# A change to a kernel

A Trainium2 kernel in raw Bass. Each change is traced through the code before it is run; then its result is given, and at the end why.

## The inputs

From the reference program:

~~~python
D_MODEL = 1024
BATCH = 1
SEQ = 256
DEPTH = 2
GRID_W = 64
RMS_EPS = 1e-6
LB_FLOOR = 1e-12
MASK_VALUE = -1e30
A_DK = 128
A_DV = A_DK
A_WIDTH = D_MODEL // 2
A_HEADS = A_WIDTH // A_DK
HGRN_CHUNK = 32
B_DH = 64
B_WIDTH = D_MODEL - A_WIDTH
B_HEADS = B_WIDTH // B_DH
NA_KR = 8
NA_KC = 16
C_CONFIGS = ((128, 1), (512, 4), (2048, 16))
C_GROUPS = len(C_CONFIGS)
C_DH = 64
C_WIDTH = D_MODEL // 2
C_HPG = C_WIDTH // C_DH
ATTN_BLOCK = 128
POOL_WINDOWS = (2, 4, 8, 16)
POOL_CH = D_MODEL - C_WIDTH
POOL_GC = POOL_CH // len(POOL_WINDOWS)
D_FF = ((8 * D_MODEL // 3 + 255) // 256) * 256
FFN_CONV = 3
EVEN_IN = 5 * A_WIDTH + 3 * B_WIDTH
ODD_IN = 3 * C_GROUPS * C_WIDTH + POOL_CH
MIX_W = D_MODEL
N_EVEN = (DEPTH + 1) // 2
N_ODD = DEPTH // 2
kernel_name = 'hybrid_hgrn2_natten_dilated_pool_encoder'
F32 = jnp.float32
_drawn_inputs = setup_inputs
def setup_inputs(seed: int = 0) -> dict:
    key = jax.random.key(seed)
    ks = jax.random.split(key, 20)
    nrm = lambda k, shape, s=1.0: s * jax.random.normal(k, shape, F32)
    return {
        'x': nrm(ks[0], (BATCH, SEQ, D_MODEL)),
        'c': nrm(ks[1], (BATCH, D_MODEL)),
        'ada_w': nrm(ks[2], (DEPTH, D_MODEL, 6 * D_MODEL), 0.5 * D_MODEL ** -0.5),
        'ada_b': nrm(ks[3], (DEPTH, 6 * D_MODEL), 0.02),
        'norm_mix_g': 1.0 + nrm(ks[4], (DEPTH, D_MODEL), 0.1),
        'norm_ffn_g': 1.0 + nrm(ks[5], (DEPTH, D_MODEL), 0.1),
        'even_w_in': nrm(ks[6], (N_EVEN, D_MODEL, EVEN_IN), D_MODEL ** -0.5),
        'even_w_out': nrm(ks[7], (N_EVEN, MIX_W, D_MODEL), MIX_W ** -0.5),
        'hgrn_lb_logits': nrm(ks[8], (N_EVEN, A_WIDTH)),
        'hgrn_norm_g': 1.0 + nrm(ks[9], (N_EVEN, A_DV), 0.1),
        'na_rpb': nrm(ks[10], (N_EVEN, B_HEADS, 2 * NA_KR - 1, 2 * NA_KC - 1), 0.1),
        'odd_w_in': nrm(ks[11], (N_ODD, D_MODEL, ODD_IN), D_MODEL ** -0.5),
        'odd_w_out': nrm(ks[12], (N_ODD, MIX_W, D_MODEL), MIX_W ** -0.5),
        'pool_w': nrm(ks[13], (N_ODD, len(POOL_WINDOWS), POOL_GC, POOL_GC), POOL_GC ** -0.5),
        'pool_scale': 1.0 + nrm(ks[14], (N_ODD, POOL_CH), 0.1),
        'ffn_w_up': nrm(ks[15], (DEPTH, D_MODEL, 2 * D_FF), D_MODEL ** -0.5),
        'ffn_conv_w': nrm(ks[16], (DEPTH, FFN_CONV, D_FF), FFN_CONV ** -0.5),
        'ffn_conv_b': nrm(ks[17], (DEPTH, D_FF), 0.02),
        'ffn_w_down': nrm(ks[18], (DEPTH, D_FF, D_MODEL), D_FF ** -0.5),
        'final_norm_g': 1.0 + nrm(ks[19], (D_MODEL,), 0.1),
    }
def setup_inputs(seed=0):
    import zlib
    import numpy as np
    out = dict(_drawn_inputs(seed))
    spreads = {}
    factors = {'hgrn_norm_g': 3.635, 'na_rpb': 8.0, 'pool_scale': 3.041, 'ffn_conv_b': 8.0}
    for name, (base, spread) in spreads.items():
        noise = np.random.default_rng([zlib.crc32(name.encode()), seed]).standard_normal(out[name].shape)
        drawn = base * np.exp(spread * noise) if base else spread * noise
        out[name] = __import__('jax').numpy.asarray(drawn.astype(out[name].dtype))
    for name, factor in factors.items():
        out[name] = (out[name] * factor).astype(out[name].dtype)
    return out
~~~

## The kernel

This version passes the check below. Parts that the changes do not touch are left out, as marked.

~~~python
from contextlib import ExitStack
import numpy as np
import concourse.bass as bass
from concourse import mybir
ALU = mybir.AluOpType
ACT = mybir.ActivationFunctionType
AX_X = mybir.AxisListType.X
F32 = mybir.dt.float32
F32R = mybir.dt.float32r
I32 = mybir.dt.int32
P = 128
D = 1024
T = 256
# ... lines 14 to 20 left out
GRID_W, NA_KR, NA_KC = 64, 8, 16
NA_HEADS, DH = 8, 64
A_HEADS = 4
# ... lines 24 to 27 left out
UNIT = 2048
RAW = 4
SPLIT = 2
EI, EO, UP0, DN0, OI, OO, UP1, DN1, UNITS = (0, 16, 20, 42, 53, 73, 77, 99, 110)
# ... lines 32 to 40 stand in the diff
C_ID, C_MEAN, C_EPS = 0, 128, 256
C_PICK = C_EPS + 1
C_HMEAN = C_PICK + 63
C_DIST = C_HMEAN + P
# ... lines 45 to 51 stand in the diff
V_NMIX, V_NFFN, V_FIN, V_PSC, V_LB, V_HG, V_CB = 104, 120, 136, 144, 148, 152, 153
V_CW = 197
V_ALL = V_CW + 2 * 3 * FT
NORM_AT = (0, 10, 18, 28)
# ... lines 56 to 58 left out
def shape_constants():
# ... lines 60 to 66 left out
    for t in range(TT):
        query = RES * b + 2 * t + half
        keys = np.concatenate([np.tile(RES * (key % 64) + key // 64, (P, 1)), np.tile(RES * np.arange(64), (P, 2)) + (2 * t + half)[:, None]], 1)
        group = np.concatenate([np.zeros((P, T), int), np.repeat(np.where(half, 2, 1)[:, None], 64, 1),
                                np.repeat(np.where(half, 1, 2)[:, None], 64, 1)], 1)
        off = np.abs(keys - query[:, None])
        window = np.array([w for w, _ in C_CONFIGS])[group]
        dil = np.array([d for _, d in C_CONFIGS])[group]
        ok = (off % dil == 0) & (off <= window // 2 // dil * dil)
        a[:, C_DIST + t * ROW:C_DIST + (t + 1) * ROW] = np.where(ok, off, BIG)
    for h in range(C_HEADS):
        a[:, C_SLOPE + 2 * h] = np.where(half, -slope(2, h), -slope(1, h))
        a[:, C_SLOPE + 2 * h + 1] = np.where(half, -slope(1, h), -slope(2, h))
    c, kc = (p % GRID_W)[:, None], np.arange(GRID_W)[None, :]
# ... lines 81 to 92 stand in the diff
    a[:, C_EPS] = EPS
    a[:, C_PICK + 31] = 1.0
    a[:, C_FLIP:C_FLIP + P] = (p[:, None] // GRID_W == p[None, :] // GRID_W) & (p[:, None] % GRID_W + p[None, :] % GRID_W == GRID_W - 1)
    return a
def encoder(nc, x, c, ada_w, ada_b, norm_mix_g, norm_ffn_g, even_w_in, even_w_out, hgrn_lb_logits, hgrn_norm_g,
            na_rpb, odd_w_in, odd_w_out, pool_w, pool_scale, ffn_w_up, ffn_conv_w, ffn_conv_b, ffn_w_down,
            final_norm_g, consts_in, out):
    with ExitStack() as ctx:
        place = [(nc.sbuf_base + 63) // 64 * 64]
        def at(name, shape, dt, offset):
            return nc.alloc_sbuf_tensor_at(name, shape, dt, offset=offset)
        def sb(name, shape, dt=F32):
# ... lines 105 to 107 left out
            t = at(name, shape, dt, place[0])
            place[0] += (n + 63) // 64 * 64
            return t
        def sem(name):
            return ctx.enter_context(nc.semaphore(name))
# ... lines 113 to 118 left out
        h_at = place[0]
# ... lines 120 to 123 left out
        vecs = sb("vecs", [P, V_ALL])
# ... lines 125 to 128 left out
        lbt = sb("lbt", [P, 6, A_HEADS])
# ... lines 130 to 133 left out
        arena = place[0]
        assert arena + 69 * 1024 <= nc.sbuf_usable_end, (arena, nc.sbuf_usable_end)
        K = 1024
        squared = [at(f"squared{n}", [P, KT, T], F32, arena + first * K) for n, first in enumerate((40, 60, 60, 60, 60))]
        ada_first = [at(f"ada_first{k}", [P, 2048], F32, arena + 8 * k * K)[:] for k in range(5)]
        ada_first += [ada_raw[:].rearrange("p s n -> p (s n)"), mod_acc[:, 2048:4096],
                      work[:].rearrange("p k t -> p (k t)")]
        x_tok = at("x_tok", [P, TT, D], F32, arena + 40 * K)
        rows_a = at("rows_a", [104, P], F32, arena + 48 * K)
        rows_b = at("rows_b", [93, P], F32, arena + 49 * K)
        rows_c = at("rows_c", [3 * FT, 2, P], F32, arena + 50 * K)
        nflip = at("nflip", [P, NA_HEADS, 6, GRID_W], F32, arena + 56 * K)
        ze = at("ze", [P, N_EI, 512], F32, arena)
        nbias = at("nbias", [P, NA_HEADS, 6, GRID_W], F32, arena + 32 * K)
        ns = at("ns", [P, 4, T], F32, arena + 44 * K)
        npt = at("npt", [P, 2, TT * P], F32, arena + 48 * K)
        ntok = at("ntok", [P, 2, P], F32, arena + 50 * K)
# ... lines 151 to 159 stand in the diff
        gated = at("gated", [P, 2, T], F32, arena + 46 * K)
        hid = at("hid", [P, 2, T], F32, arena + 48 * K)
        zo = at("zo", [P, N_OI, 512], F32, arena)
        wrap_hi = at("wrap_hi", [P, KT, 2 * 64], F32R, arena + 40 * K)
        wrap_lo = at("wrap_lo", [P, KT, 2 * 64], F32R, arena + 44 * K)
        cs = at("cs", [P, 4, ROW], F32, arena + 40 * K)
        cpt = at("cpt", [P, 2, ROW], F32, arena + 46 * K)
        ctok = at("ctok", [P, 2, P], F32, arena + 49 * K)
        PADW = T + 16
        pu = at("pu", [P, 4, PADW], F32, arena + 52 * K)
        pw = [at(f"pw{w}", [P, 4, PADW], F32, arena + 52 * K + (n + 1) * 4352) for n, w in enumerate((2, 4, 8))]
        pmean = at("pmean", [P, 4, T], F32, arena + 52 * K)
        y_tok = at("y_tok", [P, TT, D], F32, arena + 52 * K)
        acc = ctx.enter_context(nc.psum_tensor("acc", [P, 2, 512], F32))
        big = ctx.enter_context(nc.psum_tensor("big", [P, 4, 512], F32))
        aux = ctx.enter_context(nc.psum_tensor("aux", [P, 2, 512], F32))
        diag_banks = [aux[:, 0], aux[:, 1], acc[:, 0], acc[:, 1]]
        ident = consts[:, C_ID:C_ID + P]
        mean_w = consts[:, C_MEAN:C_MEAN + P]
        hmean_w = consts[:, C_HMEAN:C_HMEAN + P]
        qT = ze[:, 0:2, :].rearrange("p u n -> p (u n)")
        fT = [ze[:, 2:4, :].rearrange("p u n -> p (u n)"), ze[:, 4:6, :].rearrange("p u n -> p (u n)")]
        gT = ze[:, 8:10, :].rearrange("p u n -> p (u n)")
        s_ident, s_const, s_x, s_rows = sem("s_ident"), sem("s_const"), sem("s_x"), sem("s_rows")
        bias_turned, bias_kept = sem("bias_turned"), sem("bias_kept")
        s_bias, s_poolw, s_out = sem("s_bias"), sem("s_poolw"), sem("s_out")
        first_landed = [sem(f"first_landed{k}") for k in range(KT)]
        w_landed = [sem(f"w_landed{i}") for i in range(RAW)]
        s_hi, s_lo, w_used = sem("s_hi"), sem("s_lo"), sem("w_used")
        ada_landed = [sem(f"ada_landed{i}") for i in range(2)]
        rest_landed = [sem(f"rest_landed{i}") for i in range(2)]
        ada_used, acc_zeroed, mod_summed, mod_ready = sem("ada_used"), sem("acc_zeroed"), sem("mod_summed"), sem("mod_ready")
        rows_turned, vecs_ready, x_turned, x_ready, cact_ready = (
            sem("rows_turned"), sem("vecs_ready"), sem("x_turned"), sem("x_ready"), sem("cact_ready"))
        gain_ready, norm_sq, norm_sum, rstd_ready, norm_mul, h_hi_ready, h_lo_ready = (
            sem("gain_ready"), sem("norm_sq"), sem("norm_sum"), sem("rstd_ready"), sem("norm_mul"), sem("h_hi_ready"),
            sem("h_lo_ready"))
        rms_ready, gla_rms = sem("rms_ready"), sem("gla_rms")
        z_evicted, x_updated, dve_chain = sem("z_evicted"), sem("x_updated"), sem("dve_chain")
        conv_mid, conv_taps, silu_ready, hid_ready, hid_hi_ready, hid_lo_ready = (
            sem("conv_mid"), sem("conv_taps"), sem("silu_ready"), sem("hid_ready"), sem("hid_hi_ready"),
            sem("hid_lo_ready"))
        scored, shifted, exp_done, turned, probs_kept, attended, out_taken, out_turned, out_placed = (
            sem("scored"), sem("shifted"), sem("exp_done"), sem("turned"), sem("probs_kept"), sem("attended"),
            sem("out_taken"), sem("out_turned"), sem("out_placed"))
        wrapped = sem("wrapped")
        lb_diff, lb_exp, lb_ready, gate_act, gates_ready, gla_done, diag_taken, att_copied, att_ready = (
            sem("lb_diff"), sem("lb_exp"), sem("lb_ready"), sem("gate_act"), sem("gates_ready"), sem("gla_done"), sem("diag_taken"),
# ... lines 208 to 213 stand in the diff
        y_ready, y_turned, y_copied = sem("y_ready"), sem("y_turned"), [sem(f"y_copied{t}") for t in range(TT)]
        def stream(eng, first, count, unroll, step):
            trips = count // unroll
            if trips > 1:
                with eng.Fori(0, trips) as i:
                    for j in range(unroll):
                        step(i, first + j)
            elif trips == 1:
                for j in range(unroll):
# ... lines 223 to 250 stand in the diff
            sp.dma_start(consts[:, :C_HMEAN], consts_in[:, :C_HMEAN]).then_inc(s_ident, 16)
            sp.dma_start(x_tok[:], x.rearrange("b (t p) d -> p (b t) d", p=P)).then_inc(s_x, 16)
            sp.dma_start(ada_first[0], ada_w[0, 0:P, 0:2048]).then_inc(first_landed[0], 16)
# ... lines 254 to 266 left out
            def load(i, n, src, halves_of="k"):
# ... lines 268 to 270 left out
                if halves_of == "k":
                    k = src.shape[1]
                    dst = w_raw[:, slot, :].rearrange("p (k n) -> p k n", k=k)
                    for part in (slice(0, k // 2), slice(k // 2, k)):
                        sp.dma_start(dst[:, part, :], src[:, part, :]).then_inc(w_landed[slot], 16)
                else:
                    dst = w_raw[:, slot, :].rearrange("p (k h n) -> p k h n", k=KT, h=2)
                    for h in (0, 1):
                        sp.dma_start(dst[:, :, h, :], src[:, :, h, :]).then_inc(w_landed[slot], 16)
# ... lines 280 to 296 left out
            for rr in (0, 1):
                first = (NA_KR - 1 - 2 - rr) * rpb_rows + NA_KC - 1 - (GRID_W - 1)
                for h in range(NA_HEADS):
                    src = bass.AP(na_rpb.tensor, na_rpb.offset + first + h * (2 * NA_KR - 1) * rpb_rows,
                                  [[1, GRID_W], [rpb_rows, 6], [1, GRID_W]])
                    sp.dma_start(nflip[rr * GRID_W:(rr + 1) * GRID_W, h], src).then_inc(s_bias, 16)
# ... lines 303 to 322 left out
        def _(pool):
            def tile_in(l, k, q, slot, i2, t2):
                pool.wait_ge(ada_used, i2 * 2 + 2 * t2 + slot - 1)
                src = ada_w[l].rearrange("(k p) n -> k p n", p=P)[bass.ds(k, 1), :, q:q + 1024]
                pool.dma_start(ada_raw[:, slot, :], src.rearrange("k p n -> p (k n)")).then_inc(ada_landed[slot], 16)
# ... lines 328 to 338 left out
            def link(ins):
                done[0] += 1
                ins.then_inc(pool_step, 1)
                pool.wait_ge(pool_step, done[0])
# ... lines 343 to 346 left out
            pool.wait_ge(gate_act, 4)
            for d in (0, 1):
                for h in range(A_HEADS):
                    cols = slice(h * T, (h + 1) * T)
                    pool.tensor_scalar(fT[d][:, cols], fT[d][:, cols], lbt[:, 5, h:h + 1], lbt[:, 4, h:h + 1],
                                       ALU.mult, ALU.add)
# ... lines 353 to 369 stand in the diff
            pool.wait_ge(mod_gathered, 3)
            pool.memset(mod_acc[:], 0.0).then_inc(acc_zeroed, 1)
            rest(1, ADA3)
            pool.wait_ge(z_evicted, N_EI + N_OI)
            u = zo[:, 18:20, :].rearrange("p u (g t) -> p (u g) t", g=2)
            link(pool.memset(pu[:], 0.0))
            link(pool.tensor_copy(pu[:, :, 8:8 + T], u))
            s2, s4, s8 = pw
            link(pool.tensor_tensor(s2[:, :, 1:272], pu[:, :, 0:271], pu[:, :, 1:272], ALU.add))
            link(pool.tensor_tensor(s4[:, 1:4, 2:271], s2[:, 1:4, 1:270], s2[:, 1:4, 3:272], ALU.add))
            link(pool.tensor_tensor(s8[:, 2:4, 4:269], s4[:, 2:4, 2:267], s4[:, 2:4, 6:271], ALU.add))
            link(pool.tensor_tensor(s4[:, 3, 8:264], s8[:, 3, 4:260], s8[:, 3, 12:268], ALU.add))
            for g, s in enumerate((s2, s4, s8, s4)):
# ... lines 383 to 389 stand in the diff
                if isinstance(i, int) and n >= UNITS:
                    return
                if not isinstance(i, int) or n >= SPLIT:
                    act.wait_ge(w_used, i * 4 + n - SPLIT + 1)
                act.wait_ge(w_landed[n % RAW], (i + n // RAW + 1) * 32)
                for half in (0, 1):
                    part = slice(half * UNIT // 2, (half + 1) * UNIT // 2)
                    nc.scalar.activation(w_hi[:, n % SPLIT, part], w_raw[:, n % RAW, part], ACT.Copy).then_inc(s_hi, 1)
            def squares(idx, first=0, last=KT):
                for k in range(first, last):
# ... lines 400 to 403 left out
                    nc.scalar.activation(squared[idx][:, k, :], xT[:, k, :], ACT.Square).then_inc(norm_sq, 1)
            def rms(idx):
                act.wait_ge(norm_sum, idx + 1)
                nc.scalar.activation(rstd[:], aux[:, 0, 0:T], ACT.Sqrt, bias=consts[:, C_EPS:C_EPS + 1]).then_inc(
# ... lines 408 to 413 left out
            def preload_sqrt():
                nc.scalar.activation(table_sink[:], consts[:, C_EPS:C_EPS + 1], ACT.Sqrt)
            act.wait_ge(rows_turned, 1)
            nc.scalar.activation(vecs[:, 0:V_ALL], aux[:, 0, 0:V_ALL], ACT.Copy).then_inc(vecs_ready, 1)
            act.wait_ge(vecs_ready, 1)
            nc.scalar.activation(cact[:], vecs[:, V_C:V_C + KT], ACT.Silu).then_inc(cact_ready, 1)
            for b in range(4):
                act.wait_ge(x_turned, b + 1)
                nc.scalar.activation(xT[:, 2 * b:2 * b + 2, :].rearrange("p k t -> p (k t)"), big[:, b, :],
# ... lines 423 to 429 left out
            def in_step(first, zbuf, scale):
                def step(i, n):
                    act.wait_ge(w_used, i * 4 + n + 1)
                    to = zbuf[:, bass.ds(i * 4 + (n - first), 1), :].rearrange("p u n -> p (u n)")
                    nc.scalar.activation(to, acc[:, (n - first) % 2, :], ACT.Copy, scale=scale).then_inc(z_evicted, 1)
# ... lines 435 to 443 left out
            for n in range(EI + 12, EI + N_EI):
                in_step(EI, ze, 1.0)(0, n)
                d = n - EI - 12
                if d < 2:
                    nc.scalar.activation(gk[:, d, :], fT[d], ACT.Sigmoid, scale=-1.0).then_inc(gate_act, 1)
                    act.wait_ge(gate_act, 2 * d + 1)
                    nc.scalar.activation(fT[d], fT[d], ACT.Sigmoid).then_inc(gate_act, 1)
                elif d == 2:
                    nc.scalar.activation(qT, qT, ACT.Silu).then_inc(gate_act, 1)
            def attend(base, scores, kept, tokens, placed, beside=lambda s: None):
                width = scores.shape[2]
                for s in range(STEPS + 7):
                    if s < STEPS:
# ... lines 457 to 459 left out
                    if 0 <= s - 2 < STEPS:
# ... lines 461 to 464 left out
                        nc.scalar.activation(kept[:, r % 2, :], aux[:, r % 2, 0:width], ACT.Copy).then_inc(probs_kept, 1)
                    if s >= 7 and (s - 6) % 2:
                        j = (s - 6) // 2
                        act.wait_ge(out_turned, base // 2 + j + 1)
                        nc.scalar.activation(placed(j), tokens(big[:, 3, 0:P]), ACT.Copy).then_inc(out_placed, 1)
                    beside(s)
# ... lines 471 to 477 stand in the diff
            act.wait_ge(out_placed, STEPS // 2)
            nc.scalar.activation(h_hi[:, 4:8, :], work[:, 4:8, :], ACT.Copy).then_inc(h_hi_ready, 1)
            split_hi(0, EO)
            for b in (0, 1):
# ... lines 482 to 491 stand in the diff
            nc.scalar.activation(h_hi[:, 0:4, :], work[:, 0:4, :], ACT.Copy).then_inc(h_hi_ready, 1)
            def out_projection(first, idx):
                for n in range(first, first + N_EO):
# ... lines 495 to 499 left out
            def ffn(l, first_up, first_down, idx):
                norm(idx, mods[:, l, 24:32])
                def up_step(i, n):
# ... lines 503 to 506 left out
                    nc.scalar.activation(conv[:, a, :], acc[:, a, 0:T], ACT.Identity,
                                         bias=vecs[:, bass.ds(i * 4 + (V_CB + l * FT + u), 1)],
                                         scale=vecs[:, bass.ds(i * 4 + (V_CW + l * 3 * FT + FT + u), 1)]
# ... lines 510 to 527 left out
            for to, frm in ((wrap_hi, h_hi), (wrap_lo, h_lo)):
                nc.scalar.activation(to[:, :, 0:64], frm[:, :, 3 * 64:4 * 64].bitcast(F32), ACT.Copy).then_inc(wrapped, 1)
                nc.scalar.activation(to[:, :, 64:128], frm[:, :, 0:64].bitcast(F32), ACT.Copy).then_inc(wrapped, 1)
            stream(act, OI + 6, 8, 4, in_step(OI, zo, 1.0))
            for n in range(OI + 14, OI + 18):
# ... lines 533 to 535 left out
                for side in (0, 1):
                    lane = slice(64 * side, 64 * side + 64)
                    for t in range(TT):
                        residue = (2 * t + side + (0 if u < 16 else 1)) % RES
                        ins = nc.scalar.activation(zo[lane, 14 + residue, a * 256:(a + 1) * 256],
                                                   acc[lane, a, t * T:(t + 1) * T], ACT.Copy)
                ins.then_inc(z_evicted, 1)
                split_hi(0, n + SPLIT)
            for n in range(OI + 18, OI + N_OI):
                act.wait_ge(w_used, n + 1)
                nc.scalar.activation(zo[:, n - OI, :].rearrange("p (g b r) -> p g r b", g=2, r=RES),
                                     acc[:, n % 2 ^ OI % 2, :].rearrange("p (g r b) -> p g r b", g=2, r=RES),
# ... lines 548 to 553 left out
            act.wait_ge(out_placed, STEPS)
            nc.scalar.activation(h_hi[:, 0:4, :], work[:, 0:4, :], ACT.Copy).then_inc(h_hi_ready, 1)
            act.wait_ge(pool_mixed, 1)
            for g in range(4):
                nc.scalar.activation(work[:, 4 + g, :], big[:, g // 2, (g % 2) * T:(g % 2 + 1) * T], ACT.Copy,
                                     scale=vecs[:, V_PSC + g:V_PSC + g + 1]).then_inc(pool_taken, 1)
# ... lines 560 to 566 left out
            nc.scalar.activation(y_tok[:, 0, :], big[:, 0:2, :].rearrange("p b n -> p (b n)"), ACT.Copy).then_inc(y_copied[0], 1)
        @block.vector
        def _(dve):
            chained = [0]
            def link(ins):
                chained[0] += 1
                ins.then_inc(dve_chain, 1)
                dve.wait_ge(dve_chain, chained[0])
            def split_lo(i, n):
                if isinstance(i, int) and n >= UNITS:
                    return
                for half in (0, 1):
                    part = slice(half * UNIT // 2, (half + 1) * UNIT // 2)
                    dve.wait_ge(s_hi, i * 8 + 2 * n + half + 1)
                    dve.tensor_tensor(w_lo[:, n % SPLIT, part], w_raw[:, n % RAW, part],
                                      w_hi[:, n % SPLIT, part].bitcast(F32), ALU.subtract).then_inc(s_lo, 1)
            def add_tile(k, q, slot, i2, t2, landed=ada_landed, before=ADA1):
# ... lines 584 to 586 left out
                dve.wait_ge(landed[slot], (i2 + t2 + 1 - before // 2) * 16)
                sums = mod_acc[:, q * 1024:(q + 1) * 1024]
                dve.scalar_tensor_tensor(out=sums, in0=ada_raw[:, slot, :], scalar=cact[:, bass.ds(k, 1)], in1=sums,
                                         op0=ALU.mult, op1=ALU.add).then_inc(ada_used, 1)
# ... lines 591 to 593 left out
            def take_mods(e, l, first, count, bank):
                dve.wait_ge(mod_summed, e + 1)
                cols = slice(V_ADAB + 48 * l + first, V_ADAB + 48 * l + first + count)
                dve.tensor_tensor(mods[:, l, first:first + count], bank[:, P:P + count], vecs[:, cols],
                                  ALU.add).then_inc(mod_ready, 1)
                dve.wait_ge(mod_ready, e + 1)
            def make_gain(idx, l, first, v):
                dve.scalar_tensor_tensor(out=gain[:, idx, :], in0=mods[:, l, first:first + KT], scalar=1.0,
                                         in1=vecs[:, v:v + KT], op0=ALU.add, op1=ALU.mult).then_inc(gain_ready, 1)
            def reciprocal_rms(idx):
                dve.wait_ge(rms_ready, idx + 1)
                dve.reciprocal(rstd[:], rstd[:]).then_inc(rstd_ready, 1)
                dve.wait_ge(rstd_ready, idx + 1)
            def norm(idx, shift, order=lambda a: (a, a)):
# ... lines 608 to 610 left out
                for step in range(KT + 2):
                    if step < KT:
                        dve.scalar_tensor_tensor(out=order(work[:, step, :])[0], in0=order(xT[:, step, :])[1],
                                                 scalar=gain[:, idx, step:step + 1], in1=order(rstd[:])[1], op0=ALU.mult,
                                                 op1=ALU.mult).then_inc(norm_mul, 1)
# ... lines 616 to 622 left out
            def mixed_lo(value, half):
                part = slice(4 * half, 4 * half + 4)
# ... lines 625 to 629 left out
            for k in range(KT):
                dve.wait_ge(first_landed[k], 16)
                if k == 0:
                    dve.tensor_scalar(sums, ada_first[k], cact[:, 0:1], None, ALU.mult).then_inc(ada_used, 1)
                else:
                    dve.wait_ge(ada_used, k)
                    dve.scalar_tensor_tensor(out=sums, in0=ada_first[k], scalar=cact[:, k:k + 1], in1=sums,
                                             op0=ALU.mult, op1=ALU.add).then_inc(ada_used, 1)
# ... lines 638 to 654 left out
            def keep_bias(first, last):
                for b in range(first, last):
                    dve.wait_ge(bias_turned, b + 1)
                    mask = consts[:, C_NAT:C_NAT + GRID_W].unsqueeze(1).to_broadcast([P, 8, GRID_W])
                    dve.tensor_tensor(nbias[:].rearrange("p h e c -> p (h e) c")[:, 8 * b:8 * b + 8, :],
                                      big[:, b % 4, :].rearrange("p (e c) -> p e c", c=GRID_W), mask,
                                      ALU.add).then_inc(bias_kept, 1)
# ... lines 662 to 670 left out
            link(dve.reciprocal(lbt[:, 2, :], lbt[:, 1, :]))
            link(dve.tensor_tensor(lbt[:, 3, :], lbt[:, 1, :], lbt[:, 2, :], ALU.mult))
            link(dve.tensor_tensor(lbt[:, 0, :], lbt[:, 3, :], lbt[:, 3, :], ALU.subtract))
            dve.tensor_scalar(lbt[:, 4, :], lbt[:, 0, :], LB_FLOOR, None, ALU.max)
            dve.tensor_scalar(lbt[:, 5, :], lbt[:, 0, :], -1.0, 1.0, ALU.mult, ALU.add).then_inc(lb_ready, 1)
            def attend(base, scores, tok, shift, beside=lambda s: None):
                for s in range(STEPS + 4):
                    if s >= 4:
# ... lines 679 to 681 left out
                        link(dve.reciprocal(stat[:, r % 4, 3:4], stat[:, r % 4, 2:3]))
# ... lines 683 to 685 left out
                        dve.tensor_scalar(tok[:, j % 2, (r % 2) * DH:(r % 2 + 1) * DH], acc[:, r % 2, 0:DH],
                                          stat[:, r % 4, 3:4], None, ALU.mult).then_inc(out_taken, 1)
                    if s < STEPS:
# ... lines 689 to 691 left out
                        link(shift(s, 2 * (s // 4) + s % 2, s // 2 % 2))
                        link(dve.tensor_reduce(stat[:, s % 4, 0:1], scores[:, s % 4, :], AX_X, ALU.max))
                        dve.tensor_scalar(stat[:, s % 4, 1:2], stat[:, s % 4, 0:1], -1.0, None,
                                          ALU.mult).then_inc(shifted, 1)
                    beside(s)
            def nat_shift(s, h, t):
                e = 2 - 2 * t
                return dve.scalar_tensor_tensor(out=ns[:, s % 4, :], in0=big[:, s % 3, 0:T], scalar=SCALE,
                                                op0=ALU.mult, op1=ALU.add,
                                                in1=nbias[:, h, e:e + 4, :].rearrange("p e c -> p (e c)"))
            def dil_shift(s, h, t):
                for at0, at1, k in ((0, T, -slope(0, h)),
                                    (T, T + 64, consts[:, C_SLOPE + 2 * h:C_SLOPE + 2 * h + 1]),
                                    (T + 64, ROW, consts[:, C_SLOPE + 2 * h + 1:C_SLOPE + 2 * h + 2])):
                    col = C_DIST + t * ROW
                    ins = dve.scalar_tensor_tensor(out=cs[:, s % 4, at0:at1], in0=consts[:, col + at0:col + at1],
                                                   scalar=k, in1=big[:, s % 3, at0:at1], op0=ALU.mult, op1=ALU.add)
                return ins
            def add_rest(tile):
                add_tile(tile // 4, tile % 4, tile % 2, 0, (ADA1 + tile) // 2, rest_landed, ADA1 + 20)
            def later_tiles(s):
# ... lines 713 to 752 stand in the diff
                    ins = dve.tensor_copy(att[rows, :, t, t * P + SB * q:t * P + SB * (q + 1)],
                                          diag[rows].rearrange("p (h t) q -> p h t q", t=TT)[:, :, t, :])
            ins.then_inc(att_ready, 1)
            mixed_lo(MIX_AT[0] + 1, 1)
            split_lo(0, EO)
            for b in (0, 1):
# ... lines 759 to 766 stand in the diff
            keep_mods(1, 32, big[:, 0])
            mixed_lo(MIX_AT[0] + 2, 0)
            split_lo(0, EO + 1)
            take_mods(1, 0, 16, 32, big[:, 0])
            make_gain(1, 0, 32, V_NFFN)
            def out_projection(l, first):
                for n in range(first, first + N_EO):
                    dve.wait_ge(w_used, n + 1)
                    for g in (0, 1):
                        k = 2 * (n - first) + g
                        dve.scalar_tensor_tensor(out=xT[:, k, :], in0=acc[:, (n - first) % 2, g * T:(g + 1) * T],
                                                 scalar=mods[:, l, 16 + k:17 + k], in1=xT[:, k, :], op0=ALU.mult,
                                                 op1=ALU.add).then_inc(x_updated, 1)
                    if n < first + N_EO - 1:
                        split_lo(0, n + SPLIT)
            def ffn(l, first_up, first_down, idx):
# ... lines 783 to 786 left out
                def up_step(adding):
                    def step(i, n):
# ... lines 789 to 791 left out
                        tap = lambda j: vecs[:, bass.ds(i * 4 + (V_CW + l * 3 * FT + j * FT + u), 1)]
                        dve.wait_ge(conv_mid, nu + 1)
                        dve.scalar_tensor_tensor(out=conv[:, a, 1:T], in0=acc[:, a, 0:T - 1], scalar=tap(0),
                                                 in1=conv[:, a, 1:T], op0=ALU.mult, op1=ALU.add).then_inc(conv_taps, 1)
                        dve.wait_ge(conv_taps, nu * 2 + 1)
                        dve.scalar_tensor_tensor(out=conv[:, a, 0:T - 1], in0=acc[:, a, 1:T], scalar=tap(2),
                                                 in1=conv[:, a, 0:T - 1], op0=ALU.mult, op1=ALU.add).then_inc(conv_taps, 1)
                        split_lo(i, n + SPLIT)
                        dve.wait_ge(silu_ready, nu + 1)
                        dve.tensor_tensor(hid[:, a, :], gated[:, a, :], acc[:, a, T:2 * T], ALU.mult).then_inc(hid_ready, 1)
# ... lines 802 to 816 left out
                for k in range(KT):
# ... lines 818 to 821 left out
                    dve.scalar_tensor_tensor(out=xT[:, k, :], in0=big[:, k // 2, (k % 2) * T:(k % 2 + 1) * T],
                                             scalar=mods[:, l, 40 + k:41 + k], in1=xT[:, k, :], op0=ALU.mult,
                                             op1=ALU.add).then_inc(x_updated, 1)
# ... lines 825 to 845 left out
            dve.tensor_tensor(mod_rows[:], mod_rows[:], acc[0:32, 1, 0:P], ALU.add).then_inc(mod_kept, 1)
# ... lines 847 to 852 left out
            for k in range(KT):
                dve.scalar_tensor_tensor(out=work[:, k, :], in0=xT[:, k, :], scalar=vecs[:, V_FIN + k:V_FIN + k + 1],
                                         in1=rstd[:], op0=ALU.mult, op1=ALU.mult).then_inc(y_ready, 1)
            dve.wait_ge(y_turned, 2)
            dve.tensor_copy(y_tok[:, 1, :], big[:, 2:4, :].rearrange("p b n -> p (b n)")).then_inc(y_copied[1], 1)
        @block.tensor
        def _(pe):
# ... lines 860 to 898 left out
            def norm_sum_of(idx, first=0, last=KT):
                for k in range(first, last):
                    pe.wait_ge(norm_sq, KT * idx + k + 1)
                    ins = pe.matmul(aux[:, 0, 0:T], mean_w, squared[idx][:, k, :], start=(k == 0), stop=(k == KT - 1),
                                    skip_group_check=True)
# ... lines 904 to 925 left out
            for b in range(4):
                for k in (2 * b, 2 * b + 1):
                    for t in range(TT):
                        to = (k % 2) * T + t * P
# ... lines 930 to 936 left out
            def turn_bias(first, last):
                for b in range(first, last):
                    if b >= 4:
                        pe.wait_ge(bias_kept, b - 3)
                    pe.matmul(big[:, b % 4, :], consts[:, C_FLIP:C_FLIP + P],
# ... lines 942 to 951 left out
            def attend(base, width, scores_of, values_of, kept, tok, values_at, beside=lambda s: None):
                for s in range(STEPS + 6):
                    if s < STEPS:
                        if s >= 3:
                            pe.wait_ge(shifted, base + s - 2)
                        scores_of(big[:, s % 3, :], 2 * (s // 4) + s % 2, s // 2 % 2).then_inc(scored, 1)
                    beside(s)
                    if 0 <= s - 2 < STEPS:
# ... lines 960 to 963 left out
                        for j in range(width // P):
                            ins = pe.transpose(aux[:, r % 2, j * P:(j + 1) * P],
                                               (ns if base == 0 else cs)[:, r % 4, j * P:(j + 1) * P], ident)
                        ins.then_inc(turned, 1)
                    if 0 <= s - 3 < STEPS:
# ... lines 969 to 974 left out
                        values_of(acc[:, r % 2, 0:DH], kept[:, r % 2, :], 2 * (r // 4) + r % 2,
                                  r // 2 % 2).then_inc(attended, 1)
                    if s >= 6 and s % 2 == 0:
                        j = (s - 6) // 2
                        pe.wait_ge(out_taken, base + 2 * j + 2)
                        if j >= 1:
                            pe.wait_ge(out_placed, base // 2 + j)
                        pe.transpose(big[:, 3, 0:P], tok[:, j % 2, :], ident).then_inc(out_turned, 1)
# ... lines 983 to 987 left out
            def nat_values(dst, probs, h, t):
                for kt in range(TT):
                    v = ze[:, 14 + h // 4, kt * T + (h % 4) * DH:kt * T + (h % 4 + 1) * DH]
                    ins = pe.matmul(dst, probs[:, kt * P:(kt + 1) * P], v, start=(kt == 0), stop=(kt == TT - 1))
# ... lines 992 to 1022 stand in the diff
            for b in (0, 1):
                for hd in (2 * b, 2 * b + 1):
                    for t in range(TT):
                        v = ze[:, 6 + hd // 2, t * T + (hd % 2) * P:t * T + (hd % 2 + 1) * P]
                        ins = pe.matmul(acc[:, b, (hd % 2) * T:(hd % 2 + 1) * T], v, att[:, hd, t, :], start=(t == 0),
                                        stop=(t == TT - 1))
# ... lines 1029 to 1035 stand in the diff
            def ffn(l, first_up, first_down, idx):
                norm_sum_of(idx, 6)
                units(first_up, first_up, N_UP, feature_major, hid_ready, l * FT, h_from=NORM_AT[idx])
                def down_unit(i, n):
# ... lines 1040 to 1045 left out
                    for kk, g in order:
# ... lines 1047 to 1049 left out
                            ins = three(big[:, g // 2, (g % 2) * T:(g % 2 + 1) * T],
# ... lines 1051 to 1067 left out
            mod_sum(2, ADA3, 16, aux[:, 1])
            norm_sum_of(2)
            mod_turn(2, 16, aux[:, 1])
# ... lines 1071 to 1075 left out
            def dil_scores(bank, h, t):
# ... lines 1077 to 1081 left out
                for side in (0, 1):
                    tok0 = t * P + 64 * side
                    for block, g in enumerate((1, 2) if side == 0 else (2, 1)):
                        at0 = T + 64 * block
                        ins = pe.matmul(bank[64 * side:64 * side + 64, at0:at0 + 64], rows(0, g, tok0, 64),
                                        rows(6, g, tok0, 64), start=True, stop=True, skip_group_check=True)
# ... lines 1088 to 1105 left out
            pe.wait_ge(pool_step, POOL_STEPS)
# ... lines 1107 to 1142 left out
~~~

## The check

Each version is built for the chip and then run in the instruction-level simulator with its race detector on. The run must end, and the outputs must be finite and agree with the reference within bounds. A version can fail by a data race, a semaphore race, a deadlock, NaN or inf, wrong values, a read of memory that it has not written, or a refusal by the build. The simulator fills memory that was never written with NaN and refuses most reads of bytes that still belong to an earlier tile.

## Change 1, to the kernel above

~~~diff
--- before.py
+++ after.py
@@ -32,9 +32,9 @@
 N_EI, N_EO, N_UP, N_DN, N_OI, N_OO = 16, 4, FT, FT // 2, 20, 4
 ADA0, ADA1, ADA2, ADA3, ADAS = 0, 8, 40, 56, 88
 LEVELS = (1, 2, 4, 8, 16, 32, 64, 128)
-GLA_STEPS = [(0, 0)] + [(d, h) for h in LEVELS for d in (0, 1)]
-SMALL = [s for s, (_, h) in enumerate(GLA_STEPS) if h < 64]
+GLA_STEPS = 1 + len(LEVELS)
 SB = 64
+SMALL = 1 + LEVELS.index(SB)
 STEPS = 16
 RES = 4
 ROW = T + 2 * T // RES
@@ -45,7 +45,7 @@
 C_SLOPE = C_DIST + TT * ROW
 C_NAT = C_SLOPE + 2 * C_HEADS
 C_LVL = C_NAT + GRID_W
-C_INV = C_LVL + 12 * SB
+C_INV = C_LVL + (SMALL - 1) * SB
 C_FLIP = C_INV + 4 * T
 C_ALL = C_FLIP + P
 V_C, V_ADAB = 0, 8
@@ -81,12 +81,8 @@
     first = np.clip(c - NA_KC // 2, 0, GRID_W - NA_KC)
     a[:, C_NAT:C_NAT + GRID_W] = np.where((kc >= first) & (kc < first + NA_KC), 0.0, -BIG)
     s, q = (p % SB)[:, None], np.arange(SB)[None, :]
-    for d in (0, 1):
-        for n, h in enumerate(LEVELS[:6]):
-            same = s // (2 * h) == q // (2 * h)
-            late, early = (q, s) if d == 0 else (s, q)
-            at = C_LVL + (d * 6 + n) * SB
-            a[:, at:at + SB] = same & (late % (2 * h) >= h) & (early % (2 * h) < h)
+    for n, h in enumerate(LEVELS[:SMALL - 1]):
+        a[:, C_LVL + n * SB:C_LVL + (n + 1) * SB] = (s // (2 * h) == q // (2 * h)) & (s // h != q // h)
     for g, w in enumerate(WINDOWS):
         lo, hi = np.clip(key - w // 2, 0, T), np.clip(key + w - w // 2, 0, T)
         a[:, C_INV + g * T:C_INV + (g + 1) * T] = 1.0 / (hi - lo).astype(np.float32)
@@ -151,9 +147,10 @@
         diag = at("diag", [P, A_HEADS * TT, SB], F32, arena + 20 * K)
         gk = at("gk", [P, 2, A_HEADS * T], F32, arena + 60 * K)
         att = at("att", [P, A_HEADS, TT, T], F32, arena + 32 * K)
-        gex = [at("gex0", [P, A_HEADS * T], F32, arena + 40 * K)[:], at("gex1", [P, A_HEADS * T], F32, arena + 22 * K)[:]]
-        gq_l = [at(f"gq_l{n}", [P, 2, A_HEADS * T], F32, a)[:] for n, a in enumerate((h_at, arena + 44 * K))]
-        gk_l = [at(f"gk_l{n}", [P, 2, A_HEADS * T], F32, a)[:] for n, a in enumerate((h_at + 8 * K, arena + 52 * K))]
+        gex = [at("gex0", [P, A_HEADS * T], F32, arena + 56 * K)[:], at("gex1", [P, A_HEADS * T], F32, h_at + 12 * K)[:]]
+        gq_l = [at(f"gq_l{n}", [P, A_HEADS * T], F32, a)[:] for n, a in enumerate((h_at, arena + 44 * K))]
+        gk_l = [at(f"gk_l{n}", [P, A_HEADS * T], F32, a)[:] for n, a in enumerate((h_at + 8 * K, arena + 52 * K))]
+        gk_own = at("gk_own", [P, A_HEADS * T], F32, h_at + 4 * K)[:]
         hid_hi = at("hid_hi", [P, FT, T], F32R, arena)
         hid_lo = at("hid_lo", [P, FT, T], F32R, arena + 22 * K)
         conv = at("conv", [P, 2, T], F32, arena + 44 * K)
@@ -208,6 +205,7 @@
             sem("att_copied"), sem("att_ready"))
         gla_out, gla_sq, gla_mean, gla_normed, gla_cleared = (
             sem("gla_out"), sem("gla_sq"), sem("gla_mean"), sem("gla_normed"), sem("gla_cleared"))
+        ahead_grown, own_ready = sem("ahead_grown"), sem("own_ready")
         gla_ready = [sem("gla_ready_back"), sem("gla_ready_ahead")]
         down_summed, mod_gathered, mod_kept = sem("down_summed"), sem("mod_gathered"), sem("mod_kept")
         pool_step, pool_mixed, pool_taken = sem("pool_step"), sem("pool_mixed"), sem("pool_taken")
@@ -223,28 +221,14 @@
                     step(0, first + j)
             for j in range(trips * unroll, count):
                 step(0, first + j)
-        def gla_level(eng, d, h, link):
-            inc, exc = fT[d], gex[d]
-            halves = lambda a: a.rearrange("p (b two h) -> p b two h", two=2, h=h)
-            qs, ks = (1, 0) if d == 0 else (0, 1)
-            n = LEVELS.index(h)
-            if n >= 2:
-                eng.wait_ge(gla_done, 2 * n - 2 + d)
-            q = eng.tensor_tensor(halves(gq_l[n % 2][:, d, :])[:, :, qs, :], halves(qT)[:, :, qs, :],
-                                  halves(inc)[:, :, qs, :], ALU.mult)
-            if h == 1:
-                q.then_inc(gla_ready[d], 1)
-            else:
-                eng.tensor_tensor(halves(gk_l[n % 2][:, d, :])[:, :, ks, :], halves(gk[:, d, :])[:, :, ks, :],
-                                  halves(exc)[:, :, ks, :], ALU.mult).then_inc(gla_ready[d], 1)
-            eng.wait_ge(gla_ready[d], n + 1 + (d == 0))
-            if h < 128:
-                edge = h - 1 if d == 0 else 0
-                nb = A_HEADS * T // (2 * h)
-                total = halves(inc)[:, :, qs, edge:edge + 1].to_broadcast([P, nb, h])
-                link(eng.tensor_tensor(halves(exc)[:, :, ks, :], halves(exc)[:, :, ks, :], total, ALU.mult))
-                before = halves(inc)[:, :, ks, edge:edge + 1].to_broadcast([P, nb, h])
-                link(eng.tensor_tensor(halves(inc)[:, :, qs, :], halves(inc)[:, :, qs, :], before, ALU.mult))
+        def half_of(a, h, side):
+            return a.rearrange("p (b two h) -> p b two h", two=2, h=h)[:, :, side, :]
+        def take_part(eng, to, frm, factor, h, side):
+            return eng.tensor_tensor(half_of(to, h, side), half_of(frm, h, side), half_of(factor, h, side), ALU.mult)
+        def grow(eng, to, d, h, side):
+            edge = h - 1 if d == 0 else 0
+            total = half_of(fT[d], h, 1 - side)[:, :, edge:edge + 1].to_broadcast([P, A_HEADS * T // (2 * h), h])
+            return eng.tensor_tensor(half_of(to, h, side), half_of(to, h, side), total, ALU.mult)
         block = ctx.enter_context(nc.Block())
         @block.sync
         def _(sp):
@@ -353,17 +337,21 @@
                     ins = pool.tensor_scalar(gk[:, d, cols], gk[:, d, cols], lbt[:, 5, h:h + 1], None, ALU.mult)
             ins.then_inc(gates_ready, 1)
             pool.wait_ge(z_evicted, N_EI)
-            for factors in (gq_l[0], gk_l[0], gk_l[1]):
-                pool.memset(factors, 0.0).then_inc(gla_cleared, 1)
-            pool.wait_ge(out_placed, STEPS // 2)
-            pool.memset(gex[1], 1.0).then_inc(gla_cleared, 1)
             pool.wait_ge(gates_ready, 1)
-            pool.wait_ge(gla_cleared, 5)
-            pool.wait_ge(gate_act, 5)
-            for h in LEVELS:
-                if h == 2:
-                    pool.wait_ge(gla_cleared, 6)
-                gla_level(pool, 1, h, link)
+            pool.tensor_tensor(gk_own, gk[:, 0, :], gk[:, 1, :], ALU.add).then_inc(own_ready, 1)
+            for exc in gex:
+                pool.memset(exc, 1.0).then_inc(gla_cleared, 1)
+            pool.wait_ge(gla_cleared, 2)
+            for n, h in enumerate(LEVELS):
+                if n >= 2:
+                    pool.wait_ge(gla_done, n)
+                take_part(pool, gk_l[n % 2], gk[:, 1, :], gex[1], h, 1).then_inc(gla_ready[1], 1)
+                pool.wait_ge(gla_ready[1], n + 1)
+                if h < 128:
+                    link(grow(pool, gex[1], 1, h, 1))
+                    pool.wait_ge(gla_ready[0], n + 1)
+                    grow(pool, fT[1], 1, h, 0).then_inc(ahead_grown, 1)
+                    pool.wait_ge(ahead_grown, n + 1)
             pool.wait_ge(mod_gathered, 2)
             pool.memset(mod_acc[:], 0.0).then_inc(acc_zeroed, 1)
             head(1, ADA2)
@@ -383,7 +371,7 @@
                 link(pool.tensor_tensor(pmean[:, g, :], s[:, g, 8:8 + T], consts[:, C_INV + g * T:C_INV + (g + 1) * T],
                                         ALU.mult))
             pool.tensor_tensor(pmean[:], pmean[:], u, ALU.subtract).then_inc(pool_step, 1)
-        POOL_STEPS = 2 * (len(LEVELS) - 1) + 11
+        POOL_STEPS = len(LEVELS) - 1 + 11
         @block.scalar
         def _(act):
             def split_hi(i, n):
@@ -471,7 +459,7 @@
             attend(0, ns, npt, lambda a: a, lambda j: work[:, 4 + j // 2, (j % 2) * P:(j % 2 + 1) * P])
             nc.scalar.activation(gT, gT, ACT.Silu).then_inc(gate_act, 1)
             preload_sqrt()
-            act.wait_ge(gla_done, len(GLA_STEPS))
+            act.wait_ge(gla_done, GLA_STEPS)
             flat = att[0:SB].rearrange("p h t n -> p h (t n)")
             for cols in (slice(SB, 6 * SB), slice(7 * SB, 8 * SB)):
                 nc.scalar.activation(flat[:, :, cols], big[0:SB, :, cols], ACT.Copy).then_inc(att_copied, 1)
@@ -482,10 +470,10 @@
                 act.wait_ge(gla_out, b + 1)
                 nc.scalar.activation(work[:, 2 * b:2 * b + 2, :].rearrange("p k t -> p (k t)"), acc[:, b, :],
                                      ACT.Copy).then_inc(gla_sq, 1)
-                nc.scalar.activation(gq_l[1][:, 0, b * 512:(b + 1) * 512], acc[:, b, :], ACT.Square).then_inc(gla_sq, 1)
+                nc.scalar.activation(gq_l[1][:, b * 512:(b + 1) * 512], acc[:, b, :], ACT.Square).then_inc(gla_sq, 1)
             for b in (0, 1):
                 act.wait_ge(gla_mean, b + 1)
-                nc.scalar.activation(gk_l[1][:, 0, b * 512:(b + 1) * 512], aux[:, b, :], ACT.Sqrt,
+                nc.scalar.activation(gk_l[1][:, b * 512:(b + 1) * 512], aux[:, b, :], ACT.Sqrt,
                                      bias=consts[:, C_EPS:C_EPS + 1]).then_inc(gla_rms, 1)
             split_hi(0, EO + 1)
             act.wait_ge(gla_normed, 2)
@@ -713,40 +701,40 @@
                 if s < STEPS and s % 2:
                     add_rest(20 + s // 2)
             attend(0, ns, ntok, nat_shift, later_tiles)
-            dve.wait_ge(out_placed, STEPS // 2)
-            dve.memset(gex[0], 1.0).then_inc(gla_cleared, 1)
             def take_diag(s):
-                d, h = GLA_STEPS[s]
-                n = SMALL.index(s)
                 dve.wait_ge(gla_done, s + 1)
-                src = diag_banks[n % 4].rearrange("p (b q) -> p b q", q=SB)
-                if h == 0:
+                src = diag_banks[s % 4].rearrange("p (b q) -> p b q", q=SB)
+                if s == 0:
                     dve.tensor_copy(diag[:], src).then_inc(diag_taken, 1)
                 else:
-                    dve.wait_ge(diag_taken, n)
-                    col = C_LVL + (d * 6 + LEVELS.index(h)) * SB
+                    dve.wait_ge(diag_taken, s)
+                    col = C_LVL + (s - 1) * SB
                     mask = consts[:, col:col + SB].bitcast(I32).unsqueeze(1).to_broadcast([P, A_HEADS * TT, SB])
                     dve.copy_predicated(diag[:], mask, src).then_inc(diag_taken, 1)
             dve.wait_ge(gates_ready, 1)
             dve.wait_ge(gate_act, 5)
-            dve.wait_ge(gla_cleared, 5)
-            dve.tensor_tensor(gk_l[0][:, 0, :], gk[:, 0, :], gk[:, 1, :], ALU.add).then_inc(gla_ready[0], 1)
+            dve.wait_ge(gla_cleared, 2)
             for n, h in enumerate(LEVELS):
-                if n == 1:
-                    dve.wait_ge(gla_cleared, 6)
-                gla_level(dve, 0, h, link)
-                if n == 0:
-                    dve.memset(gq_l[1], 0.0).then_inc(gla_cleared, 1)
+                if n >= 2:
+                    dve.wait_ge(gla_done, n)
+                take_part(dve, gq_l[n % 2], qT, fT[0], h, 1)
+                take_part(dve, gk_l[n % 2], gk[:, 0, :], gex[0], h, 0)
+                if n >= 1:
+                    dve.wait_ge(ahead_grown, n)
+                take_part(dve, gq_l[n % 2], qT, fT[1], h, 0).then_inc(gla_ready[0], 1)
+                dve.wait_ge(gla_ready[0], n + 1)
+                if h < 128:
+                    link(grow(dve, gex[0], 0, h, 0))
+                    link(grow(dve, fT[0], 0, h, 1))
                 if n >= 4:
                     add_rest(24 + n)
-                for s in ([0] if n == 0 else [2 * n - 1, 2 * n]):
-                    if s in SMALL:
-                        take_diag(s)
-            dve.wait_ge(gla_done, len(GLA_STEPS))
+                if n < SMALL:
+                    take_diag(n)
+            dve.wait_ge(gla_done, GLA_STEPS)
             flat = att[SB:P].rearrange("p h t n -> p h (t n)")
             for cols in (slice(0, SB), slice(2 * SB, 7 * SB)):
                 dve.tensor_copy(flat[:, :, cols], big[SB:P, :, cols])
-            dve.wait_ge(diag_taken, len(SMALL))
+            dve.wait_ge(diag_taken, SMALL)
             for q in range(P // SB):
                 rows = slice(SB * q, SB * (q + 1))
                 for t in range(TT):
@@ -759,8 +747,8 @@
                 part = slice(b * 512, (b + 1) * 512)
                 o = work[:, 2 * b:2 * b + 2, :].rearrange("p k t -> p (k t)")
                 dve.wait_ge(gla_rms, b + 1)
-                link(dve.reciprocal(gk_l[1][:, 0, part], gk_l[1][:, 0, part]))
-                link(dve.scalar_tensor_tensor(out=o, in0=o, scalar=vecs[:, V_HG:V_HG + 1], in1=gk_l[1][:, 0, part],
+                link(dve.reciprocal(gk_l[1][:, part], gk_l[1][:, part]))
+                link(dve.scalar_tensor_tensor(out=o, in0=o, scalar=vecs[:, V_HG:V_HG + 1], in1=gk_l[1][:, part],
                                               op0=ALU.mult, op1=ALU.mult))
                 dve.wait_ge(gate_act, 6)
                 dve.tensor_tensor(o, o, gT[:, part], ALU.mult).then_inc(gla_normed, 1)
@@ -992,31 +980,37 @@
                 return ins
             pe.wait_ge(z_evicted, 14)
             attend(0, T, nat_scores, nat_values, npt, ntok, N_EI)
-            for s, (d, h) in enumerate(GLA_STEPS):
-                level = 0 if h == 0 else LEVELS.index(h)
-                pe.wait_ge(gla_ready[d], 1 if h == 0 else level + 1 + (d == 0))
-                queries = qT if h == 0 else gq_l[level % 2][:, d, :]
-                keys = gk[:, d, :] if h == 1 else gk_l[level % 2][:, d, :]
-                if h < SB:
-                    n = SMALL.index(s)
-                    if n >= 4:
-                        pe.wait_ge(diag_taken, n - 3)
+            for s in range(GLA_STEPS):
+                if s == 0:
+                    pe.wait_ge(own_ready, 1)
+                    pe.wait_ge(gate_act, 5)
+                    queries, keys = qT, gk_own
+                else:
+                    for ready in gla_ready:
+                        pe.wait_ge(ready, s)
+                    h = LEVELS[s - 1]
+                    queries, keys = gq_l[(s - 1) % 2], gk_l[(s - 1) % 2]
+                if s < SMALL:
+                    if s >= 4:
+                        pe.wait_ge(diag_taken, s - 3)
                     for hd in range(A_HEADS):
                         for b in range(T // SB):
                             toks = slice(hd * T + b * SB, hd * T + (b + 1) * SB)
                             row, col = (b % 2) * SB, (hd * TT + b // 2) * SB
-                            ins = pe.matmul(diag_banks[n % 4][row:row + SB, col:col + SB], keys[:, toks], queries[:, toks],
+                            ins = pe.matmul(diag_banks[s % 4][row:row + SB, col:col + SB], keys[:, toks], queries[:, toks],
                                             start=True, stop=True, skip_group_check=True)
                 else:
+                    pe.wait_ge(out_placed, STEPS // 2)
                     for hd in range(A_HEADS):
                         for b in range(T // (2 * h)):
-                            left, right = 2 * h * b, 2 * h * b + h
-                            ktok, qtok = (left, right) if d == 0 else (right, left)
-                            row, t = ktok % P, ktok // P
-                            ins = pe.matmul(big[row:row + h, hd, t * T + qtok:t * T + qtok + h],
-                                            keys[:, hd * T + ktok:hd * T + ktok + h],
-                                            queries[:, hd * T + qtok:hd * T + qtok + h], start=True, stop=True,
-                                            skip_group_check=True)
+                            for d in (0, 1):
+                                left, right = 2 * h * b, 2 * h * b + h
+                                ktok, qtok = (left, right) if d == 0 else (right, left)
+                                row, t = ktok % P, ktok // P
+                                ins = pe.matmul(big[row:row + h, hd, t * T + qtok:t * T + qtok + h],
+                                                keys[:, hd * T + ktok:hd * T + ktok + h],
+                                                queries[:, hd * T + qtok:hd * T + qtok + h], start=True, stop=True,
+                                                skip_group_check=True)
                 ins.then_inc(gla_done, 1)
             pe.wait_ge(att_copied, 2)
             pe.wait_ge(att_ready, 1)
@@ -1029,7 +1023,7 @@
                 ins.then_inc(gla_out, 1)
             for b in (0, 1):
                 pe.wait_ge(gla_sq, 2 * b + 2)
-                pe.matmul(aux[:, b, :], hmean_w, gq_l[1][:, 0, b * 512:(b + 1) * 512], start=True, stop=True).then_inc(
+                pe.matmul(aux[:, b, :], hmean_w, gq_l[1][:, b * 512:(b + 1) * 512], start=True, stop=True).then_inc(
                     gla_mean, 1)
             mod_sum(1, ADA2, 32, big[:, 0])
             mod_turn(1, 32, big[:, 0])
~~~

### Trace

1. Hunks in order.
   - Constants: `GLA_STEPS = 1 + len(LEVELS)` = 9 and `SMALL = 1 + LEVELS.index(SB)` = 7. `C_INV` now starts 6·64 columns after `C_LVL`, and one mask serves each level.
   - Buffers: `gex`, `gq_l`, `gk_l` move or shrink to 4 KiB each, and `gk_own` is new at `h_at + 4 * K`.
   - Semaphores: `ahead_grown` and `own_ready` are added.
   - `gla_level` is replaced by `half_of`, `take_part`, `grow`.
   - Pool: own keys, two memsets, and a loop for the backward keys, `gex[1]` and `fT[1]`.
   - `POOL_STEPS` is changed.
   - ACT: the `gla_done` count and unindexed `gq_l[1]`, `gk_l[1]`.
   - DVE: a loop for all queries, forward keys, `gex[0]` and `fT[0]`, with `take_diag(n)`.
   - PE: nine steps, both directions in one step, and an added `out_placed` wait.

2. Masks. For h=1 the mask is same pair and different element; for h=32 it is same 64-block and different half. With key s early and query q late, the entry is forward; the opposite is backward. The old two masks were exactly these disjoint sets. Levels 1 to 32 give `SMALL - 1` = 6 masks, and `col = C_LVL + (s - 1) * SB` for s=1..6 ends at 6·64. The diagonal comes from step 0 with `gk_own` as the sum of both keys. The values agree.

3. Recurrence. Forward: `grow(dve, gex[0], 0, h, 0)` takes `fT[0]` on side 1 at edge h-1, the product over the later half, before `grow(dve, fT[0], 0, h, 1)` changes that half. `link` separates the two. Backward: `gex[1]` side 1 takes `fT[1]` side 0 at edge 0, then `fT[1]` side 0 takes side 1 at edge 0. Both are the old formulas. At h=1 `gex` is 1.0, so the key is `gk`, as needed.

4. Is every byte of the factors written before PE reads it? Level n writes `gq_l` side 1 from `fT[0]` and side 0 from `fT[1]`, both on DVE. `gk_l` side 0 comes from DVE and side 1 from Pool. The halves cover all 1024 columns, so the removed zero memsets are not missed. PE waits for both `gla_ready` semaphores at s. Level 0 is step 1 and each count is 1; level 7 is step 8 and each count is 8.

5. Reuse of slots. At n=2, DVE and Pool wait `gla_done` 2, which means steps 0 and 1 are complete; step 1 read slot 0. At n=7 they wait 7, so step 6, level 5, slot 1 is complete. The off-by-one suspicion closes.

6. `fT[1]` is now shared. DVE reads side 0 of level n after `ahead_grown` ≥ n, which Pool reaches at the end of its iteration n-1. Pool's write at level n waits `gla_ready[0]` ≥ n+1, attached to DVE's last read. The first read, n=0, is covered by `gates_ready`. At n=7 DVE needs 7, and Pool increments for h=1..64, seven times.

7. Addresses. `gk_own` at h_at+4..8K and `gex[1]` at h_at+12..16K lie inside the 16 KiB that Pool used to memset after `z_evicted` N_EI; the same wait precedes them. `gex[0]` at 56..60K and `gk_l[1]` at 52..56K lie inside the old `gk_l[1]` at 52..60K, memset at that same point. `gk` begins at 60K. `gq_l[1]` at 44..48K is exactly `ns`. DVE first writes it at n=1, after its `attend` and after `take_diag(0)`, which waits `gla_done` 1. PE's step 0 follows all its transposes of `ns`, and those follow the exponentials. That orders it.

8. `gq_l[0]`, `gk_l[0]` on DVE: `gla_cleared` 2 follows Pool's `z_evicted` wait. Later owners: ACT writes `h_hi[:, 4:8]` over `gk_own` after `gla_done` 9. The `mixed_lo` on half 1, over `gex[1]`, comes after DVE's `gla_done` 9. Pool's last read of `gex[1]` carries `gla_ready[1]` 8, which PE waited for in step 8.

9. Removed `out_placed` waits. Does PE now overwrite `big[:, 3]` while ACT reads it? Steps 0 to 6 use `aux` and `acc` only; steps 7 and 8 wait `out_placed` 8. The `big` score banks were read by DVE before `shifted`, already behind PE's transposes. For `aux`, the values need the copied probabilities; for `acc`, the last transpose at s=20, j=7 waits `out_taken` 16.

10. Diagonal banks. Step 4 reuses `aux[:, 0]` after `diag_taken` 1, step 6 reuses `acc[:, 0]` after 3. `take_diag(n)` waits `gla_done` n+1 and `diag_taken` n. The reads and writes of a bank are ordered, so the Trainium skill's PSUM bank-collision rule is respected.

11. Deadlock. DVE iteration n, for n < `SMALL`, ends by waiting for PE step n, which needs ready counts n. DVE has given n+1. Pool gives n in its iteration n-1, which from iteration 2 on waits `gla_done` n-1, and whose earlier growth needed `gla_ready[0]` n-1. `ahead_grown` n needs `gla_ready[0]` n, given in DVE iteration n-1. Pool's first iteration waits for DVE after attention, but DVE's attention needs nothing from Pool's loop. The loads for tiles 28 to 31 are on lines left out; their place relative to the loop is unchanged. No cycle appears.

12. `POOL_STEPS`: Pool links 7 growths of `gex[1]`; the `fT[1]` growth uses `ahead_grown`. The pooling adds 6 links, 4 means and one final increment, 11. The total 18 matches `len(LEVELS) - 1 + 11`. ACT's Silu of `qT` is `gate_act` 5, waited by DVE and PE; Pool no longer reads `qT`.

13. Large levels. h=64 writes rows 0:64 at columns 64:128 and 448:512, and rows 64:128 at 0:64 and 384:448. h=128 writes all rows at 128:384. ACT's slices 64:384 and 448:512, and DVE's 0:64 and 128:448, cover only written bytes.

14. Could DVE and Pool writing `gk_l` together be a race? At h=1 their 4-byte elements alternate, but no byte is shared, since `half_of` gives step-2 patterns on opposite sides. Only an extent-based comparison would object, and nothing printed indicates one. Operands are all SBUF on Pool, so its PSUM ban is not touched.

15. Forecast: a pass. The riskiest new access is DVE's read of `fT[1]` while Pool grows it; `dve.wait_ge(ahead_grown, n)` and `pool.wait_ge(gla_ready[0], n + 1)` close it. The residual doubt is the interleaved write of `gk_l`, and the lines left out.

Verdict before the run: it passes the check (chance of passing: 86 in 100).

### Result

The version passed the check.

## Why change 1 passed

A near version failed with a data race:

~~~text
PsumBankConflict: PSUM bank conflict (core 0): PE WRITE(big) and the earlier Activation READ(big) both use PSUM bank 5, partitions 0-31, and nothing orders them: the earlier instruction is Activation instruction #117 and engine PE is only synchronized with Activation instructions through #116.
Prior Instruction I-1135 : ACT Activation wait:S[out_turned]>=8 out=[dt.float32@work_57_set+1920:[[2048, 128], [1, 128]]] in=[dt.float32@big_set+1536:[[2048, 128], [1, 128]], 0, 1, 0] func=ActivationFunctionType.Copy  update:S[out_placed]++1
[cut]
~~~

From that version to this one:

~~~diff
--- before.py
+++ after.py
@@ -1001,4 +1001,5 @@
                                             start=True, stop=True, skip_group_check=True)
                 else:
+                    pe.wait_ge(out_placed, STEPS // 2)
                     for hd in range(A_HEADS):
                         for b in range(T // (2 * h)):
~~~

The most fragile place is bank `big[:, 3]` at the end of the first attention. PE's last transpose (j = 7) waits only for `out_placed` 7. ACT's eighth copy, from `big[:, 3, 0:P]`, may therefore still be running when PE goes on.

Before the change, Pool and DVE each held `wait_ge(out_placed, STEPS // 2)` ahead of a `gex` memset, and PE received that order through `gla_ready`. The change moves both memsets and drops both waits. Steps 0 to 6 write only `aux` and `acc`. Step 7 (h = 64) first writes `big`, with `hd` = 3 reaching `big[:, 3]`. PE's new `pe.wait_ge(out_placed, STEPS // 2)` waits for 8 and restores the order.

The near version lacks exactly that line. Its message names a PE write of `big` against the ACT copy that waits `out_turned` 8, with PE synchronized only through the previous Activation instruction. Bank 5 is `big[:, 3]` if `acc` and `big` take banks in declaration order.

The deciding rule is in the message and in the Trainium skill's PSUM page: two engines on one bank and quadrant must be ordered, whichever bytes they touch.

For the shared `fT[1]`, `ahead_grown` and `gla_ready[0]` order DVE's reads and Pool's growth both ways.

On a chip. No chip run of this version is shown, and a pass in the simulator leaves that open.

The trace in hindsight. The forecast was right. Step 9 decided it: it asked whether PE overwrites `big[:, 3]` during ACT's read and closed it with the wait for `out_placed` 8, the line whose absence failed the near version. Step 14 raised an extent-based objection to DVE and Pool interleaving in `gk_l`; the pass shows that this checker reports no race there. Step 7 on the exponentials, step 8 on the halves of `h_hi` and `h_lo`, step 9 on the kept probabilities and step 11 on the tile loads rested partly on left-out lines. Step 15 called the `fT[1]` read the riskiest access; no printed run tests that pair without its waits.

To carry over. When a change removes or moves an instruction on one engine along with its wait, list which other engines received order through it, and check that each is still ordered, by its own wait or through another engine's signal, before its first read or write of that PSUM bank.
